# A change to a kernel

A Trainium2 kernel in raw Bass. Each change is traced through the code before it is run; then its result is given, and at the end why.

## The inputs

From the reference program:

~~~python
D_MODEL = 1024
BATCH = 1
SEQ = 1024
DEPTH = 1
HEAD_DIM = 64
RET_HEADS = 8
NSA_Q_HEADS = 8
NSA_KV_HEADS = 2
NSA_GROUP = NSA_Q_HEADS // NSA_KV_HEADS
RET_WIDTH = RET_HEADS * HEAD_DIM
NSA_WIDTH = NSA_Q_HEADS * HEAD_DIM
MIX_WIDTH = RET_WIDTH + NSA_WIDTH
KV_WIDTH = NSA_KV_HEADS * HEAD_DIM
RET_CHUNK = 128
RET_THETA = 10000.0
ROPE_THETA = 500000.0
ROPE_DIM = HEAD_DIM // 4
CMP_BLOCK = 32
CMP_STRIDE = 16
CMP_HIDDEN = 256
SEL_BLOCK = 64
SEL_TOPK = 16
WINDOW = 512
NSA_QBLOCK = 64
N_BRANCH = 3
D_FF = 2816
CONV_WIDTH = 3
PLE_DIM = 256
EPS = 1e-6
IN_SIZES = [RET_WIDTH, RET_WIDTH, RET_WIDTH, RET_WIDTH,
            NSA_WIDTH,
            KV_WIDTH, KV_WIDTH, KV_WIDTH, KV_WIDTH, KV_WIDTH, KV_WIDTH,
            NSA_Q_HEADS * N_BRANCH]
IN_WIDTH = int(sum(IN_SIZES))
IN_SPLITS = [int(v) for v in np.cumsum(IN_SIZES)[:-1]]
kernel_name = 'hymba_retnet_nsa_convffn_ple'
_drawn_inputs = setup_inputs
def setup_inputs(seed: int = 0) -> dict:
    key = jax.random.key(seed)
    ks = jax.random.split(key, 24)
    nrm = lambda k, shape, s: jax.random.normal(k, shape, jnp.float32) * s
    L = DEPTH
    inp = {}
    inp['x'] = nrm(ks[0], (BATCH, SEQ, D_MODEL), 1.0)
    inp['p'] = nrm(ks[1], (DEPTH, BATCH, SEQ, PLE_DIM), 1.0)
    offset = jax.random.randint(ks[2], (BATCH, 1), 0, 4096, dtype=jnp.int32)
    inp['positions'] = offset + jnp.arange(SEQ, dtype=jnp.int32)[None, :]
    inp['norm_mix_w'] = 1.0 + nrm(ks[3], (L, D_MODEL), 0.02)
    inp['w_in'] = nrm(ks[4], (L, D_MODEL, IN_WIDTH), D_MODEL ** -0.5)
    inp['ret_gn_w'] = 1.0 + nrm(ks[5], (L, RET_WIDTH), 0.02)
    inp['cmp_pos'] = nrm(ks[6], (L, CMP_BLOCK, HEAD_DIM), 0.02)
    inp['cmp_k_w1'] = nrm(ks[7], (L, CMP_BLOCK * HEAD_DIM, CMP_HIDDEN), (CMP_BLOCK * HEAD_DIM) ** -0.5)
    inp['cmp_k_w2'] = nrm(ks[8], (L, CMP_HIDDEN, HEAD_DIM), CMP_HIDDEN ** -0.5)
    inp['cmp_v_w1'] = nrm(ks[9], (L, CMP_BLOCK * HEAD_DIM, CMP_HIDDEN), (CMP_BLOCK * HEAD_DIM) ** -0.5)
    inp['cmp_v_w2'] = nrm(ks[10], (L, CMP_HIDDEN, HEAD_DIM), CMP_HIDDEN ** -0.5)
    inp['w_out'] = nrm(ks[11], (L, MIX_WIDTH, D_MODEL), MIX_WIDTH ** -0.5)
    inp['norm_ffn_w'] = 1.0 + nrm(ks[12], (L, D_MODEL), 0.02)
    inp['ffn_w_up'] = nrm(ks[13], (L, D_MODEL, 2 * D_FF), D_MODEL ** -0.5)
    inp['ffn_conv_w'] = nrm(ks[14], (L, CONV_WIDTH, D_FF), CONV_WIDTH ** -0.5)
    inp['ffn_conv_b'] = nrm(ks[15], (L, D_FF), 0.01)
    inp['ffn_w_down'] = nrm(ks[16], (L, D_FF, D_MODEL), D_FF ** -0.5)
    inp['ple_w'] = nrm(ks[17], (L, PLE_DIM, D_MODEL), PLE_DIM ** -0.5)
    inp['ple_gate_w'] = nrm(ks[18], (L, D_MODEL, D_MODEL), D_MODEL ** -0.5)
    inp['final_norm_w'] = 1.0 + nrm(ks[19], (D_MODEL,), 0.02)
    return inp
def setup_inputs(seed=0):
    import zlib
    import numpy as np
    out = dict(_drawn_inputs(seed))
    spreads = {}
    factors = {'norm_mix_w': 3.512,
     'ret_gn_w': 6.956,
     'cmp_pos': 57.99,
     'norm_ffn_w': 11.945,
     'ffn_conv_b': 32.301,
     'final_norm_w': 22.845,
     'p': 8.0,
     'ple_w': 8.0,
     'ple_gate_w': 8.0}
    for name, (base, spread) in spreads.items():
        noise = np.random.default_rng([zlib.crc32(name.encode()), seed]).standard_normal(out[name].shape)
        drawn = base * np.exp(spread * noise) if base else spread * noise
        out[name] = __import__('jax').numpy.asarray(drawn.astype(out[name].dtype))
    for name, factor in factors.items():
        out[name] = (out[name] * factor).astype(out[name].dtype)
    return out
~~~

## The kernel

This version passes the check below. Parts that the changes do not touch are left out, as marked.

~~~python
from contextlib import ExitStack
import numpy as np
import concourse.bass as bass
from concourse import mybir
ALU = mybir.AluOpType
ACT = mybir.ActivationFunctionType
AX_X = mybir.AxisListType.X
F32 = mybir.dt.float32
F32R = mybir.dt.float32r
BF16 = mybir.dt.bfloat16
I32 = mybir.dt.int32
P = 128
S = 1024
D = 1024
NT = S // P
NK = D // P
HD = 64
RH = 8
QH = 8
G = 2
RG = QH // G
CMP_BLOCK, CMP_STRIDE, CMP_HID = 32, 16, 256
NCMP = (S - CMP_BLOCK) // CMP_STRIDE + 1
CJ = CMP_BLOCK // 2
WIN_T = 4
# ... lines 26 to 46 left out
C_KD = C_DT + RH * P
C_QD = C_KD + RH
C_CD = C_QD + RH
C_INV = C_CD + RH
C_HALF = C_INV + NA
C_N = C_HALF + NT
def constants():
# ... lines 54 to 58 left out
    n = np.arange(NCMP)[None, None, :]
    t = np.arange(NT)[None, :, None] * P + np.arange(P)[:, None, None]
    cm = np.zeros((P, NT, HD))
    cm[:, :, :NCMP] = np.where(n * CMP_STRIDE + CMP_BLOCK - 1 <= t, 0.0, MASKED)
    c[:, C_CMP:C_CMP + NT * HD] = cm.reshape(P, -1)
    log_g = np.log1p(-np.exp2(-5.0 - np.arange(RH)))
    for h in range(RH):
# ... lines 66 to 69 left out
    for at, half, theta in ((0, ROPE_R, 10000.0), (ROPE_R, ROPE_N, 500000.0)):
# ... lines 71 to 83 left out
        self.nc, self.at = nc, at
    def put(self, name, shape, dt):
        size = {BF16: 2}.get(dt, 4) * int(np.prod(shape[1:]))
        t = self.nc.alloc_sbuf_tensor_at(name, shape, dt, offset=self.at)
        self.at += (size + 127) // 128 * 128
        return t
def build(nc, xt, x, pt, pos, cst_d, wmix_d, wffn_d, gnw, w_in, cpos, ck_w1, ck_w2, cv_w1, cv_w2,
          w_out, w_up, conv_d, w_down, ple_w, ple_gw, fnw, out):
    proj_d = nc.dram_tensor("proj_d", [S, 6 * CH + 2 * P], F32, **DBG).ap()
    reto_d = nc.dram_tensor("reto_d", [S, RH * HD], F32, **DBG).ap()
    ctx = ExitStack()
    with ctx:
# ... lines 96 to 99 left out
        ps = ctx.enter_context(nc.psum_tensor("ps", [P, 8, 512], F32))
# ... lines 101 to 103 left out
        ident_b = base.put("ident_b", [P, P], BF16)
# ... lines 105 to 109 left out
        cmp_b = masks_b[:, 2 * P:].rearrange("p (t n) -> p t n", t=NT)
        START = base.at
        r1 = Region(nc, START)
        xth = r1.put("xth", [P, NK, S], F32R)
        xtl = r1.put("xtl", [P, NK, S], F32R)
# ... lines 115 to 119 left out
        NST = 3
# ... lines 121 to 129 left out
        gnb = r1.put("gnb", [P, RH * HD], F32)
# ... lines 131 to 134 left out
        q2 = r.put("q2", [P, RH, 2, HD], F32R)
        k2 = r.put("k2", [P, RH, 2, HD], F32R)
        kd = r.put("kd", [P, RH, HD], F32)
        kdh = r.put("kdh", [P, RH, 2, HD], F32R)
        kdl = r.put("kdl", [P, RH, 2, HD], F32R)
        vh_at = r.at
        vh = r.put("vh", [P, RH, HD], F32R)
        vl = r.put("vl", [P, RH, HD], F32R)
# ... lines 143 to 148 left out
        stf = r.put("stf", [P, RH, HD], F32)
        stt = r.put("stt", [P, RH, HD], F32)
        sh = r.put("sh", [P, RH, HD], F32R)
        sl = r.put("sl", [P, RH, HD], F32R)
        oc_at = r.at
        oc = r.put("oc", [P, RH, HD], F32)
        osq = r.put("osq", [P, RH, HD], F32)
        oout = r.put("oout", [P, RH, HD], F32)
        gst = r.put("gst", [P, 4, RH], F32)
        r = Region(nc, ret_at)
        xraw = r.put("xraw", [P, NK, S], F32)
        xsq = r.put("xsq", [P, 2, CH], F32)
        xacc = r.put("xacc", [P, S], F32)
        assert r.at <= r1.at + 44 * 1024
        r = Region(nc, ret_at)
        posi = nc.alloc_sbuf_tensor_at("posi", [P, NT], I32, offset=r1.at + 44 * 1024)
        ang_r = Region(nc, r1.at + 44 * 1024 + 64)
        posf = ang_r.put("posf", [P, NT], F32)
        ang = ang_r.put("ang", [P, NT, NA], F32)
        turns = ang_r.put("turns", [P, NT, NA], F32)
        red = ang_r.put("red", [P, NT, NA], F32)
        red2 = ang_r.put("red2", [P, NT, NA], F32)
        ones = ang_r.put("ones", [P, 1], F32)
        a = Region(nc, START)
        nsah = a.put("nsah", [P, 4, S], F32R)
        nsal = a.put("nsal", [P, 4, S], F32R)
# ... lines 175 to 184 stand in the diff
        prob = a.put("prob", [P, 2, RG, NPR], F32)
        NPT = 2
        pth = a.put("pth", [P, NPT, 512], F32R)
        ptl = a.put("ptl", [P, NPT, 512], F32R)
        NPW = 2
        ptw = a.put("ptw", [P, NPW, 512], F32)
        comb = a.put("comb", [P, 2, 2 * P], F32)
# ... lines 192 to 206 stand in the diff
        assert ret_at + NT * 2 * P * 4 <= q2_at
        b = Region(nc, q2_at)
        ksraw = b.put("ksraw", [P, NT, 2, P], F32)
        cvraw = nc.alloc_sbuf_tensor_at("cvraw", [P, 2, NPAIR, G, 2, HD], F32, offset=b.at)
        kspl = b.put("kspl", [P, 2, NT, G, 3, HD], F32R)
        assert b.at <= AQ_AT and b.at <= oc_at
        xw = nc.alloc_sbuf_tensor_at("xw", [P, 2 * NK, S], F32, offset=START)
        KTW = 2 * HD + 2
        b = Region(nc, rop_at)
        kT = b.put("kT", [P, 2, 8, KTW], F32)
        assert b.at <= rstd_at
        b = Region(nc, wraw_at + 2 * RG * HD * 4)
        chidT = b.put("chidT", [P, 2, 2, G * NCMP], F32)
        cw2 = b.put("cw2", [P, 2, 2, HD], F32)
        cposb = b.put("cposb", [P, CJ], F32)
        hb = b.put("hb", [P, 2, 2], F32)
        warm = b.put("warm", [P, 2], F32)
        assert b.at <= stage_at
        c2 = nc.alloc_sbuf_tensor_at("c2", [G * NCMP, 3 * HD], F32R, offset=rop_at + 8448)
        assert rop_at + 8448 + 3 * HD * 4 <= rstd_at
# ... lines 227 to 243 left out
        hth = f.put("hth", [P, NK, S], F32R)
        htl = f.put("htl", [P, NK, S], F32R)
# ... lines 246 to 255 left out
        gate = f.put("gate", [P, S + 2], F32)
        taps = f.put("taps", [P, 2, 4], F32)
        act_ = f.put("act_", [P, S], F32)
        FFA_AT = f.at
        ffa = f.put("ffa", [P, S], F32)
        ffh = f.put("ffh", [P, 2, S], F32R)
        ffl = f.put("ffl", [P, 2, S], F32R)
# ... lines 263 to 295 left out
        peh = g.put("peh", [P, NP_, S], F32R)
        peraw = nc.alloc_sbuf_tensor_at("peraw", [P, NP_, S], F32, offset=g.at)
        pel = g.put("pel", [P, NP_, S], F32R)
# ... lines 299 to 309 left out
        red_done, sin_done = sem("red_done"), sem("sin_done")
# ... lines 311 to 370 left out
        KSTEPS = [(br, g_, q4) for br in range(2) for g_ in range(G) for q4 in range(2)]
# ... lines 372 to 376 left out
        qk_done, nb_done, exp_done, norm_done, pv_done = (
            sem("qk_done"), sem("nb_done"), sem("exp_done"), sem("norm_done"), sem("pv_done"))
        csub_done, CSUB0, cexp_done, CEXP0 = q2h_done, NT, k2h_done, NT
# ... lines 380 to 397 left out
        NV = NT * G
        def key_tiles(v):
            t = v // G
            w0 = max(0, t - WIN_T)
            return ([(0, j, j * P, P) for j in range(t + 1)]
                    + [(1, j, S + (j - w0) * P, P) for j in range(w0, t + 1)]
                    + [(2, 0, S + (WIN_T + 1) * P, NCMP)])
        def plan_attention():
            per = 2 * RG
            slots = [[] for _ in range(per * (NV + 1) + 3)]
            for v in range(NV):
# ... lines 409 to 422 left out
                if v + 1 < NV:
# ... lines 424 to 454 left out
        TURN_AFTER = {n + 2: closes(n) for n in range(OPS - 2) if closes(n) is not None}
# ... lines 456 to 463 left out
        OW_SLOTS = {2 * RG * NV + 4 + i: n for n, i in enumerate((1, 3, 4))}
# ... lines 465 to 475 left out
        def _(sp):
# ... lines 477 to 517 left out
            for i, col in enumerate((0, 3)):
                at = 5 * CH + col * P
                for g_ in range(G):
                    for b_ in range(2):
                        src = proj_d[:, at + g_ * HD:at + (g_ + 1) * HD].rearrange("(t p b) d -> b p t d", p=P, b=2)[b_]
                        sp.dma_start(cvraw[:, i, :, g_, b_], src).then_inc(cvraw_in, 16)
# ... lines 524 to 534 left out
            def load_q(v):
                if v >= 2:
                    sp.wait_ge(aql_done, v - 1)
                t, g_ = divmod(v, G)
                at = 4 * CH + g_ * RG * HD
                sp.dma_start(aqr[:, v % 2], proj_d[t * P:(t + 1) * P, at:at + RG * HD]).then_inc(aqr_in[v % 2], 16)
            def load_ret(t):
                if t >= 2:
                    sp.wait_ge(tr_full, turns_of["turn_ret", t - 2] + 1)
                sp.dma_start(aro[:, t % 2], reto_d[t * P:(t + 1) * P, :]).then_inc(aro_in[t % 2], 16)
# ... lines 545 to 551 left out
            for v in range(2, NV):
# ... lines 553 to 559 left out
            sp.wait_ge(tr_full, turns_of["turn_p", NV - 2, len(key_tiles(NV - 2)) - 1] + 1)
            for i in range(3):
                load_ow(i)
            sp.wait_ge(qk_done, 2 * RG * NV)
# ... lines 564 to 567 left out
            sp.wait_ge(nsal_done, NV)
            sp.dma_start(wfb[:], wffn_d.partition_broadcast(P)).then_inc(wfb_in, 16)
            def ffn_load(f, u, q, first):
                for i in range(2):
                    if first:
                        sp.wait_ge(exp_done, 2 * RG * NV)
                    else:
                        sp.wait_ge(wul_done, 2 * f + i - 1)
                    sp.dma_start(wuraw[:, i], w_up[bass.ds(f, 1), :, i * NK * P:(i + 1) * NK * P]
                                 .rearrange("o p (k n) -> p (o k) n", n=2 * P)).then_inc(wu_in[i], 16)
                if first:
# ... lines 579 to 581 left out
                sp.dma_start(wdraw[:], w_down[bass.ds(f, 1)].rearrange("o p n -> p (o n)")).then_inc(wd_in, 16)
                if q is not None:
                    sp.wait_ge(conv_done, f - 1)
                sp.dma_start(taps[:, u], conv_d[bass.ds(f, 1)].rearrange("o p n -> p (o n)")).then_inc(taps_in[u], 16)
# ... lines 586 to 610 left out
        def _(pool):
# ... lines 612 to 639 left out
            def ret_norm(r):
                pool.wait_ge(var_done, r + 1)
                nc.gpsimd.tensor_tensor(gst[:, 3], gst[:, 2], cst[:, C_HALF:C_HALF + RH], ALU.pow).then_inc(orstd_done, 1)
# ... lines 643 to 664 left out
        def _(act):
# ... lines 666 to 693 left out
            def evac(s):
# ... lines 695 to 701 left out
                src, dst, by = ps[:, proj_bank(s), :], stage[:, s % NST, :], rstd[:, t:t + 1]
                if c in (4, 5):
                    nc.scalar.activation(dst, src, ACT.Copy, scale=by).then_inc(copy_ev, 1)
                elif c == 2:
                    nc.scalar.activation(dst, src, ACT.Copy, scale=by).then_inc(act_ev, 1)
                elif c == 3:
                    nc.scalar.activation(dst, src, ACT.Silu, scale=by).then_inc(act_ev, 1)
                else:
                    nc.scalar.activation(dst[:, 0:2 * P], src[:, 0:2 * P], ACT.Copy, scale=by)
                    nc.scalar.activation(gates[:, t].rearrange("p a b -> p (a b)"), src[:, 2 * P:2 * P + 3 * QH],
                                         ACT.Sigmoid, scale=by).then_inc(act_ev, 1)
            def heads(i):
                return rin[:, i].rearrange("p (a d) -> p a d", a=RH)
# ... lines 715 to 730 left out
            def kd_high(r):
# ... lines 732 to 736 left out
                nc.scalar.activation(kdh[:], bc(kd[:].rearrange("p a (o d) -> p a o d", o=1), [P, RH, 2, HD]),
# ... lines 738 to 775 left out
            def kT_copy(i):
                act.wait_ge(kt_done, i + 1)
                for g_ in range(G):
                    ins = nc.scalar.activation(kT[:, i, :, g_ * HD:(g_ + 1) * HD],
                                               ps[:, 2 + 2 * i + g_, :].rearrange("p (m b) -> p b m", b=8), ACT.Copy)
# ... lines 781 to 785 left out
            for s in range(NS + 1):
                for k in range(NK):
                    if k == 0 and s >= 1:
                        evac(s - 1)
                    if s < NS and (j := slice_at(s, k)) is not None:
# ... lines 791 to 800 left out
            def gelu(i):
                act.wait_ge(hb_done, HB0 + i + 1)
                for half in range(2):
                    at = half * (KTW - 1)
                    src = ps[:, 6 + i, at:at + 2 * HD].rearrange("p (g n) -> p g n", g=G)[:, :, 0:NCMP]
# ... lines 806 to 808 left out
            def k_copy(e):
                br, g_, q4 = KSTEPS[e]
                act.wait_ge(kk_done, e + 1)
                nc.scalar.activation(aks[:, br, g_, q4 * 512:(q4 + 1) * 512], ps[:, kk_bank(e), :], ACT.Copy).then_inc(aks_done, 1)
# ... lines 813 to 816 left out
                    act.wait_ge(tr_full, turns_of["turn_q", v - 1] + 1)
                nc.scalar.activation(aq2[:, :, 0], aqr[:, v % 2].rearrange("p (r d) -> p r d", r=RG), ACT.Copy,
                                     scale=SCALE).then_inc(aqh_done, 1)
            def q_turned(st):
                v = st[1]
                act.wait_ge(tr_full, turns_of[st] + 1)
                if v >= 2:
                    act.wait_ge(qk_done, 2 * RG * (v - 1))
                nc.scalar.activation(aqt[:, v % 2], ps[:, turn_bank(st), :], ACT.Copy).then_inc(tr_h, 1)
            def exponentials(v, i):
                n, t = 2 * RG * v + i, v // G
                r_, br = divmod(i, 2)
                act.wait_ge(nb_done, n + 1)
                if v >= 2:
                    act.wait_ge(tr_full, turns_of["turn_p", v - 2, len(key_tiles(v - 2)) - 1] + 1)
                s_, pr = ps[:, 2 * br:2 * br + 2, :].rearrange("p a n -> p (a n)"), prob[:, v % 2, r_]
                m, q = n % 4, n // 2 % 4
                if br == 0:
                    nc.scalar.activation(pr[:, 0:(t + 1) * P], s_[:, 0:(t + 1) * P], ACT.Exp, bias=nb[:, m:m + 1],
# ... lines 836 to 847 stand in the diff
            def p_high(st):
                at = place_of[st]
                w = key_tiles(st[1])[st[2]][3]
                act.wait_ge(tr_full, turns_of[st] + 1)
                if freed_by[st]:
                    act.wait_ge(pv_done, freed_by[st])
                to = ptw[0:w, at] if whole(st) else pth[0:w, at]
                nc.scalar.activation(to, ps[0:w, turn_bank(st), :], ACT.Copy).then_inc(tr_h, 1)
            def ret_high(st):
                t = st[1]
                act.wait_ge(tr_full, turns_of[st] + 1)
                nc.scalar.activation(reth[:, :, t * P:(t + 1) * P], ps[:, turn_bank(st), :].rearrange("p (k n) -> p k n", k=4),
                                     ACT.Copy).then_inc(tr_h, 1)
            def ow_high(i):
                ow_in(act, i)
                nc.scalar.activation(owh[i][:], owraw[i][:], ACT.Copy).then_inc(owh_done, 1)
            def swap(st):
                v = st[1]
                act.wait_ge(pv_done, outs_of[v, len(key_tiles(v)) - 1] + 1)
# ... lines 867 to 872 left out
            def nsa_high(st):
                v = st[1]
                t, g_ = divmod(v, G)
                act.wait_ge(csum_done, v + 1)
                nc.scalar.activation(nsah[:, 2 * g_:2 * g_ + 2, t * P:(t + 1) * P],
# ... lines 878 to 888 left out
            for part in (0, 2):
                ins = nc.scalar.activation(c2[:, part * HD:(part + 1) * HD], ps[0:G * NCMP, 1, 0:HD], ACT.Copy)
# ... lines 891 to 895 left out
            nc.scalar.activation(ckx[:, 0:G * NCMP], ps[:, 6, 0:G * NCMP], ACT.Copy).then_inc(ckx_done, 1)
# ... lines 897 to 900 left out
            nc.scalar.activation(cv2[:, :, 0:HD], ps[0:NCMP, 1, P:2 * P].rearrange("p (g d) -> p g d", g=G), ACT.Copy) \
                .then_inc(cvh_done, 1)
            for n, slot in enumerate(slots):
# ... lines 904 to 906 left out
                if n < 2 * RG * NV:
# ... lines 908 to 921 left out
            def wu_high(f, u, first):
                for i in range(2):
                    act.wait_ge(wu_in[i], 16 * f + 16)
                    if i == 0 and not first:
# ... lines 926 to 930 left out
            for n in range(OPS):
                if closes(n) is not None:
# ... lines 933 to 936 left out
            def wd_high(f, u, first):
                act.wait_ge(wd_in, 16 * f + 16)
                if not first:
# ... lines 940 to 949 left out
            def ffn_act(f, u, q, first, last=False):
                if first == 0:
                    act.wait_ge(op_done, OPS)
                if not last:
                    wu_high(f + 1, 1 - u, first == 0)
# ... lines 955 to 957 left out
                if first != 0:
                    act.wait_ge(conv_done, f)
                nc.scalar.activation(gate[:, 2:S + 2], ps[:, 0:2, :].rearrange("p a n -> p (a n)"), ACT.Copy).then_inc(gate_ev, 1)
                act.wait_ge(gate_ev, f + 1)
                act.wait_ge(taps_in[u], 16 * q + 16)
                if first != 0:
                    act.wait_ge(ffa_done, f)
                nc.scalar.activation(act_[:], gate[:, 2:S + 2], ACT.Identity, scale=taps[:, u, 2:3],
# ... lines 966 to 969 left out
                if first is None:
                    act.wait_ge(dn_done, OPS * f - OPS)
                nc.scalar.activation(ffh[:, u], ffa[:], ACT.Copy).then_inc(ffh_done, 1)
                if not last:
                    wd_high(f + 1, 1 - u, first == 0)
# ... lines 975 to 981 left out
            ffn_act(NF - 1, 1, NF // 2 - 1, None, last=True)
# ... lines 983 to 1016 left out
        def _(pe):
            def product(out, wts, xs, start, stop):
                (wh_, wl_), (xh_, xl_) = wts, xs
                first = nc.tensor.matmul(out, wh_, xh_, start=start, stop=False)
                nc.tensor.matmul(out, wh_, xl_, start=False, stop=False)
                return first, nc.tensor.matmul(out, wl_, xh_, start=False, stop=stop)
            def transpose_r(out, in_):
                return nc.tensor.transpose(out.bitcast(F32R), in_, ident_r[:])
            def project(s, k):
# ... lines 1026 to 1041 left out
                first, last = product(ps[:, proj_bank(s), 0:n], (xth[:, k, tok], xtl[:, k, tok]),
                                      (wh[:, j % RW, 0:n], wl[:, j % RW, 0:n]), k == 0, k == NK - 1)
                if (t == NT - 1 and k > 0) or (t == 0 and k == 0 and s > 0):
                    first.then_inc(w_used, 1)
                if k == NK - 1:
                    last.then_inc(pj_done, 1)
# ... lines 1048 to 1097 left out
            def state_sum(r, hd):
# ... lines 1099 to 1108 left out
                if hd == RH - 1:
# ... lines 1110 to 1122 left out
            def turn_kc(i):
# ... lines 1124 to 1130 left out
                for g_ in range(G):
                    for q in range(NPAIR):
                        mm = transpose_f(ps[:, 2 + 2 * i + g_, q * P:(q + 1) * P], cvraw[:, i, q, g_].rearrange("p b d -> p (b d)"))
# ... lines 1134 to 1175 left out
            def k_turn(e):
                br, g_, q4 = KSTEPS[e]
                pe.wait_ge(kl_done, br + 1)
                pe.wait_ge(khx_done, br + 1)
# ... lines 1180 to 1182 left out
                for x in range(2):
                    for i in range(4):
                        mm = transpose_r(ps[:, kk_bank(e) + x, i * P:(i + 1) * P],
                                         kspl[:, br, 4 * q4 + i, g_, x:x + 2].rearrange("p a d -> p (a d)"))
# ... lines 1187 to 1202 left out
            for j in range(2):
                mm = nc.tensor.matmul(ps[0:G * NCMP, 1, 0:HD], chidT[:, 0, j], cw2[:, 0, j], start=(j == 0), stop=(j == 1))
# ... lines 1205 to 1210 left out
            for x in range(2):
                mm = nc.tensor.transpose(ps[:, 6 * x, 0:G * NCMP].bitcast(F32R), c2[:, x * HD:(x + 2) * HD],
                                         ident_r[0:G * NCMP, 0:G * NCMP])
            mm.then_inc(ckt_done, 1)
            def turn_free(st):
                n = turns_of[st] - NTR
                if n >= 0:
                    if turn_list[n][0] == "turn_q" or whole(turn_list[n]):
                        pe.wait_ge(tr_h, n + 1)
                    else:
                        pe.wait_ge(tr_l, low_of(n + 1))
            def q_turn(st):
                pe.wait_ge(aql_done, st[1] + 1)
                turn_free(st)
                for i in range(RG):
                    mm = transpose_r(ps[:, turn_bank(st), i * P:(i + 1) * P], aq2[:, i].rearrange("p a d -> p (a d)"))
                mm.then_inc(tr_full, 1)
            def qk(v, i):
                n, (t, g_), (r_, br) = 2 * RG * v + i, divmod(v, G), divmod(i, 2)
# ... lines 1230 to 1265 stand in the diff
                mm.then_inc(tr_full, 1)
            def pv(st):
                v, j = st[1:]
                tiles = key_tiles(v)
                br, kt, _, w = tiles[j]
                turn, g_ = ("turn_p", v, j), v % G
                at = place_of[turn]
                if whole(turn):
                    pe.wait_ge(tr_h, turns_of[turn] + 1)
                else:
                    pe.wait_ge(tr_l, low_of(turns_of[turn] + 1))
                if j == 0 and v:
                    pe.wait_ge(csum_done, v)
                elif j == 0:
                    pe.wait_ge(kl_done, 4)
                    pe.wait_ge(cvl_done, CVL0 + 1)
                vals = cv2[:, g_] if br == 2 else av2[:, br, kt, g_]
                out_ = ps[:, 7, :]
                first, last = j == 0, j == len(tiles) - 1
                if whole(turn):
                    mm = nc.tensor.matmul(out_, vals.bitcast(F32), ptw[0:w, at], start=first, stop=last)
                else:
                    nc.tensor.matmul(out_, vals, pth[0:w, at], start=first, stop=False)
                    mm = nc.tensor.matmul(out_, vals, ptl[0:w, at], start=False, stop=last)
                mm.then_inc(pv_done, 1)
            def ret_turn(st):
# ... lines 1292 to 1294 left out
                for k in range(4):
                    mm = transpose_f(ps[:, turn_bank(st), k * P:(k + 1) * P], aro[:, t % 2, k * P:(k + 1) * P])
# ... lines 1297 to 1303 left out
            for g_ in range(G):
                for j in range(2):
                    mm = nc.tensor.matmul(ps[0:NCMP, 1, P + g_ * HD:P + (g_ + 1) * HD],
                                          chidT[:, 1, j, g_ * NCMP:(g_ + 1) * NCMP], cw2[:, 1, j], start=(j == 0), stop=(j == 1))
# ... lines 1308 to 1312 left out
            for n, slot in enumerate(slots):
                for st in slot:
                    {"turn_q": q_turn, "turn_p": p_turn, "output": pv, "turn_ret": ret_turn}.get(st[0], skip)(st)
                if n + 1 < 2 * RG * NV:
                    qk(*divmod(n + 1, 2 * RG))
            def out_product(n, k):
# ... lines 1319 to 1323 left out
                _, last = product(ps[:, unit_bank(n), :], (hi[:, k % 4, tok], lo[:, k % 4, tok]),
                                  (owh[i][:, a], owl[i][:, a]), k == 0, k == NK - 1)
                if k == NK - 1:
                    last.then_inc(op_done, 1)
# ... lines 1328 to 1339 left out
            pe.wait_ge(exp_done, 2 * RG * NV)
# ... lines 1341 to 1345 left out
            pe.wait_ge(csum_done, NV)
# ... lines 1347 to 1364 left out
            def up(f, u, part, between=None):
                for k in range(NK):
# ... lines 1367 to 1376 left out
                    if between is not None:
                        between(2 * k)
                        between(2 * k + 1)
            def down(f, u, o_, first):
# ... lines 1381 to 1384 left out
                if not first or o_ >= 4:
# ... lines 1386 to 1389 left out
            def ffn_pe(f, u, first):
# ... lines 1391 to 1393 left out
                up(f, u, 1, lambda o_: down(f, 1 - u, o_, first == 1))
# ... lines 1395 to 1458 left out
            for n in range(OPS):
# ... lines 1460 to 1469 left out
                for k in range(NK):
# ... lines 1471 to 1473 left out
                    _, last = product(ps[:, 2 + n % 2, :], (hi[:, k], lo[:, k]), (gwh[i][:, a_], gwl[i][:, a_]), k == 0, k == NK - 1)
                last.then_inc(pg_done, 1)
        @block.vector
        def _(dve):
# ... lines 1478 to 1492 left out
            def split_x(half, k):
# ... lines 1494 to 1496 left out
                nc.vector.scalar_tensor_tensor(xtl[:, k, tok], xraw[:, k, tok], wmix[:, k:k + 1], xth[:, k, tok].bitcast(F32),
                                               ALU.mult, ALU.subtract).then_inc(xl_done, 1)
# ... lines 1499 to 1507 left out
            def mean_square(half):
                tt = slice(half * NT // 2, (half + 1) * NT // 2)
                dve.wait_ge(ss_done, half + 1)
                nc.vector.tensor_scalar(ms[:, tt], ps[:, 6 + half, 0:NT // 2], 1.0 / D, EPS, ALU.mult, ALU.add).then_inc(ms_done, 1)
# ... lines 1512 to 1525 left out
            chain(nc.vector.tensor_tensor(ang[:], bc(posf[:].rearrange("p (t o) -> p t o", o=1), [P, NT, NA]),
                                          bc(cst[:, C_INV:C_INV + NA].rearrange("p (o a) -> p o a", o=1), [P, NT, NA]),
                                          ALU.mult))
            chain(nc.vector.tensor_scalar(turns[:], ang[:], 1.0 / (2 * np.pi), MAGIC, ALU.mult, ALU.add))
            chain(nc.vector.tensor_scalar(turns[:], turns[:], -MAGIC, None, ALU.add))
            for part in two_pi_parts():
                chain(nc.vector.scalar_tensor_tensor(ang[:], turns[:], -part, ang[:], ALU.mult, ALU.add))
# ... lines 1533 to 1535 left out
            chain(nc.vector.scalar_tensor_tensor(red2[:], red[:], -1.0, red[:], ALU.mult, ALU.max))
            nc.vector.tensor_scalar(red2[:], red2[:], -1.0, np.pi / 2, ALU.mult, ALU.add).then_inc(red_done, 1)
            dve.wait_ge(rstd_done, 2)
            dve.wait_ge(sin_done, 2)
            for i in range(2):
                chain(nc.vector.tensor_tensor(tab[:, i], tab[:, i], bc(rstd[:].rearrange("p (t o) -> p t o", o=1), [P, NT, NA]),
                                              ALU.mult))
            chain(nc.vector.tensor_scalar(tab[:, 2:4], tab[:, 0:2], SCALE, None, ALU.mult))
            def rope(s, src, dst, heads, half, cs):
# ... lines 1545 to 1551 left out
                nc.vector.tensor_tensor(A[:, :, 0], x1, wide(cos), ALU.mult)
                nc.vector.tensor_tensor(A[:, :, 1], x2, wide(cos), ALU.mult)
                nc.vector.tensor_tensor(B[:, :, 0], x2, wide(sin), ALU.mult)
                nc.vector.tensor_tensor(B[:, :, 1], x1, wide(sin), ALU.mult).then_inc(dve_rd, 1)
# ... lines 1556 to 1558 left out
            def evac(s):
# ... lines 1560 to 1568 left out
                if c < 2:
                    v = lambda ap: ap.rearrange("p (a d) -> p a d", d=HD)
                    rope(s, v(src), v(dst), RH, ROPE_R, (tab[:, 2 * c, t, 0:ROPE_R], tab[:, 2 * c + 1, t, 0:ROPE_R]))
# ... lines 1572 to 1576 left out
            def heads(i):
                return rin[:, i].rearrange("p (a d) -> p a d", a=RH)
            def per_head(at, n=HD):
                return bc(cst[:, at:at + RH].rearrange("p (a o) -> p a o", o=1), [P, RH, n])
# ... lines 1581 to 1589 left out
            def k_decay(r):
# ... lines 1591 to 1593 left out
                nc.vector.tensor_tensor(kd[:], heads(1), per_head(C_KD), ALU.mult).then_inc(kd_done, 1)
            def kd_low(r):
# ... lines 1596 to 1598 left out
                nc.vector.tensor_tensor(kdl[:], bc(kd[:].rearrange("p a (o d) -> p a o d", o=1), [P, RH, 2, HD]),
# ... lines 1600 to 1606 left out
            def decay(r, f):
# ... lines 1608 to 1611 left out
                nc.vector.tensor_tensor(sd[:].rearrange("p a d -> p (a d)"), ps[:, 4, :],
                                        cst[:, C_DT + 4 * f * P:C_DT + 4 * (f + 1) * P], ALU.mult).then_inc(sd_done, 1)
# ... lines 1614 to 1617 left out
            def state(r):
# ... lines 1619 to 1621 left out
                kv = ps[:, 5, :].rearrange("p (a d) -> p a d", a=RH)
                if r == 0:
                    nc.vector.tensor_copy(stf[:], kv).then_inc(st_done, 1)
                else:
                    dve.wait_ge(sl_done, r)
                    chain(nc.vector.tensor_tensor(stt[:], stf[:], per_head(C_CD), ALU.mult))
# ... lines 1628 to 1633 left out
            def o_read(r):
                dve.wait_ge(in_done, 2 * r + 2)
                intra = ps[:, 7, :].rearrange("p (a d) -> p a d", a=RH)
                if r:
                    dve.wait_ge(oout_done, r)
                    dve.wait_ge(cr_done, 2 * r)
                    chain(nc.vector.tensor_tensor(osq[:], ps[:, 6, :].rearrange("p (a d) -> p a d", a=RH),
                                                  per_head(C_QD), ALU.mult))
# ... lines 1642 to 1644 left out
            def o_center(r):
                dve.wait_ge(oread, r + 1)
                chain(nc.vector.reduce_sum(gst[:, 0], oc[:], AX_X))
                chain(nc.vector.tensor_scalar(gst[:, 1], gst[:, 0], 1.0 / HD, None, ALU.mult))
                nc.vector.tensor_tensor(oc[:], oc[:], bc(gst[:, 1].rearrange("p (a o) -> p a o", o=1), [P, RH, HD]),
                                        ALU.subtract).then_inc(osub_done, 1)
            def o_var(r):
                dve.wait_ge(osq_done, r + 1)
                chain(nc.vector.reduce_sum(gst[:, 0], osq[:], AX_X))
                nc.vector.tensor_scalar(gst[:, 2], gst[:, 0], 1.0 / HD, EPS, ALU.mult, ALU.add).then_inc(var_done, 1)
            def o_out(r):
# ... lines 1656 to 1659 left out
                chain(nc.vector.tensor_tensor(oc[:], oc[:], bc(gst[:, 3].rearrange("p (a o) -> p a o", o=1), [P, RH, HD]),
                                              ALU.mult))
                chain(nc.vector.tensor_tensor(oc[:], oc[:], gnb[:].rearrange("p (a d) -> p a d", a=RH), ALU.mult))
                nc.vector.tensor_tensor(oout[:], oc[:], heads(3), ALU.mult).then_inc(oout_done, 1)
# ... lines 1664 to 1668 left out
            for s in range(NS + 1):
                for k in range(NK):
                    if k == 0 and s >= 1:
                        evac(s - 1)
                    if s == 2 * NT and k == 1:
                        nc.vector.tensor_copy(ident_b[:], ident_f)
                        nc.vector.tensor_copy(masks_b[:], cst[:, C_DIAG:C_DT])
                    if s < NS and (j := slice_at(s, k)) is not None:
# ... lines 1677 to 1689 left out
            def hidden_bias(i):
                dve.wait_ge(hid_done, i + 1)
                src = ps[:, 6 + i, 0:2 * (KTW - 1)].rearrange("p (b n) -> p b n", b=2)[:, :, KTW - 2]
                nc.vector.tensor_copy(hb[:, i], src).then_inc(hb_done, 1)
            def k_swapped(e):
                br, g_, q4 = KSTEPS[e]
                dve.wait_ge(kk_done, e + 1)
                nc.vector.tensor_copy(akx[:, br, g_, q4 * 512:(q4 + 1) * 512], ps[:, kk_bank(e) + 1, :]).then_inc(akx_done, 1)
            def q_split_low(st):
                v = st[1]
                dve.wait_ge(aqh_done, v + 1)
                nc.vector.scalar_tensor_tensor(aq2[:, :, 1], aqr[:, v % 2].rearrange("p (r d) -> p r d", r=RG), SCALE,
                                               aq2[:, :, 0].bitcast(F32), ALU.mult, ALU.subtract).then_inc(aql_done, 1)
            def row_max(v, i):
                n, t, br = 2 * RG * v + i, v // G, i % 2
                dve.wait_ge(qk_done, n + 1)
                m = n % 4
                s_ = ps[:, 2 * br:2 * br + 2, :].rearrange("p a n -> p (a n)")
                if br == 0:
# ... lines 1709 to 1715 stand in the diff
                scores = s_[:, 5 * P:5 * P + RG * HD].rearrange("p (r n) -> p r n", r=RG)[:, :, 0:NCMP]
                maximum = mark(nc.vector.reduce_max(c_[:, C_MAX], scores, AX_X, negate=True))
                nc.vector.reduce_max(nb[:, m:m + 1], s_[:, 0:w], AX_X, negate=True).then_inc(nb_done, 1)
                dve.wait_ge(dve_chain, maximum)
                chain(nc.vector.tensor_scalar(c_[:, C_BIAS], c_[:, C_MAX], -FLOOR * SCALE, None, ALU.min))
                if v:
                    dve.wait_ge(cexp_done, CEXP0 + v)
                nc.vector.tensor_tensor(csub[:, :, 0:NCMP], scores, bc(c_[:, C_BIAS].rearrange("p (r o) -> p r o", o=1), [P, RG, NCMP]),
                                        ALU.add).then_inc(csub_done, 1)
            def invert_sum(v, r_):
                n = RG * v + r_
                dve.wait_ge(exp_done, 2 * n + 2)
                return mark(nc.vector.reciprocal(rd[:, n % 4], den[:, n % 4]))
            def cmp_tiles(v):
                at = S + (WIN_T + 1) * P
                return prob[:, v % 2, :, at:at + NCMP]
            def cmp_guard(v):
                c_ = cmpst[:, v % 2]
                dve.wait_ge(cexp_done, CEXP0 + v + 1)
                chain(nc.vector.reduce_sum(c_[:, C_DEN], cmp_tiles(v), AX_X))
                return mark(nc.vector.tensor_scalar(c_[:, C_DEN], c_[:, C_DEN], 1e-30, None, ALU.max))
            def cmp_invert(v, guarded):
                c_ = cmpst[:, v % 2]
                dve.wait_ge(dve_chain, guarded)
                return mark(nc.vector.reciprocal(c_[:, C_RD], c_[:, C_DEN]))
            def cmp_scale(v, inverted):
                c_, (t, g_) = cmpst[:, v % 2], divmod(v, G)
                dve.wait_ge(dve_chain, inverted)
                return mark(nc.vector.tensor_tensor(c_[:, C_BY], c_[:, C_RD], gates[:, t, g_ * RG:(g_ + 1) * RG, 0], ALU.mult))
# ... lines 1745 to 1751 stand in the diff
                dve.wait_ge(dve_chain, inverted)
                p_ = prob[:, v % 2, r_, 0:(t + 1) * P]
                nc.vector.tensor_scalar(p_, p_, rd[:, n % 4, 0:1], gates[:, t, hd, 1:2], ALU.mult, ALU.mult).then_inc(norm_done, 1)
            def normalize_win(v, r_):
                n, (t, g_) = RG * v + r_, divmod(v, G)
                hd = g_ * RG + r_
                p_ = prob[:, v % 2, r_, S:S + (t - max(0, t - WIN_T) + 1) * P]
                nc.vector.tensor_scalar(p_, p_, rd[:, n % 4, 1:2], gates[:, t, hd, 2:3], ALU.mult, ALU.mult).then_inc(norm_done, 1)
            def p_low(st):
                at = place_of[st]
                w = key_tiles(st[1])[st[2]][3]
                dve.wait_ge(tr_h, turns_of[st] + 1)
                low(ptl[0:w, at], ps[0:w, turn_bank(st), :], pth[0:w, at]).then_inc(tr_l, 1)
            def ret_low(st):
                t = st[1]
                dve.wait_ge(tr_h, turns_of[st] + 1)
                tok = slice(t * P, (t + 1) * P)
                low(retl[:, :, tok], ps[:, turn_bank(st), :].rearrange("p (k n) -> p k n", k=4), reth[:, :, tok]).then_inc(tr_l, 1)
            def add_parts(st):
# ... lines 1771 to 1778 left out
            def nsa_low(st):
                v = st[1]
                t, g_ = divmod(v, G)
# ... lines 1782 to 1784 left out
                low(nsal[:, 2 * g_:2 * g_ + 2, tok], c_[:, 1], nsah[:, 2 * g_:2 * g_ + 2, tok]).then_inc(nsal_done, 1)
# ... lines 1786 to 1796 left out
                low(av2[:, i, :, :, HD:], gd(vraw[:, :, i]), av2[:, i, :, :, 0:HD]).then_inc(kl_done, 1)
            dve.wait_ge(ckh_done, 1)
            low(c2[:, HD:2 * HD], ps[0:G * NCMP, 1, 0:HD], c2[:, 0:HD]).then_inc(ckl_done, 1)
            for c_ in (cks, ckx):
                nc.vector.memset(c_[:, G * NCMP:].bitcast(F32), 0.0)
            for e in range(4, 6):
                k_swapped(e)
            hidden_bias(1)
            dve.wait_ge(ckt_done, 1)
            nc.vector.tensor_copy(cks[:, 0:G * NCMP], ps[:, 0, 0:G * NCMP]).then_inc(cks_done, 1)
            for e in range(6, 8):
                k_swapped(e)
            dve.wait_ge(cvh_done, CVH0 + 1)
            low(cv2[:, :, HD:], ps[0:NCMP, 1, P:2 * P].rearrange("p (g d) -> p g d", g=G), cv2[:, :, 0:HD]).then_inc(cvl_done, 1)
            for n, slot in enumerate(slots):
                lows = [st for st in slot if st[0] in ("turn_p", "turn_ret") and not whole(st)]
                behind = n // 2 - 1
                due = 0 <= behind < RG * NV
                if n < 2 * RG * NV:
                    row_max(*divmod(n, 2 * RG))
# ... lines 1817 to 1835 stand in the diff
                if n in OW_SLOTS:
                    ow_low(OW_SLOTS[n])
            def stream_ms(t):
                dve.wait_ge(hsq_done, t + 1)
                nc.vector.tensor_scalar(hst[:, 1, t:t + 1], hst[:, 0, t:t + 1], 1.0 / D, EPS, ALU.mult, ALU.add).then_inc(hms_done, 1)
            def stream_norm(t):
                dve.wait_ge(hrs_done, t + 1)
                nc.vector.scalar_tensor_tensor(hs[:, t % 2], h[:, t], hst[:, 2, t:t + 1], wfb[:], ALU.mult, ALU.mult).then_inc(hs_done, 1)
            def out_add(n):
                t, half = UNITS[n]
                dve.wait_ge(op_done, n + 1)
                hh = h[:, t, half * CH:(half + 1) * CH]
                nc.vector.tensor_tensor(hh, hh, ps[:, unit_bank(n), :], ALU.add).then_inc(op_add, 1)
            def ht_low(t):
                tok = slice(t * P, (t + 1) * P)
                for q in range(2):
                    e = 2 * t + q
                    dve.wait_ge(ht_h, e + 1)
                    low(htl[:, 4 * q:4 * q + 4, tok], ps[:, ht_bank(e), :].rearrange("p (k n) -> p k n", k=4),
# ... lines 1855 to 1864 left out
            for n in range(OPS):
                out_add(n)
                if closes(n) is not None:
# ... lines 1868 to 1887 left out
            def ffn_dve(f, u, q, first, last=False):
                if not last:
# ... lines 1890 to 1893 left out
                nc.vector.scalar_tensor_tensor(act_[:], gate[:, 1:S + 1], taps[:, u, 1:2], act_[:], ALU.mult, ALU.add).then_inc(conv_mid, 1)
                dve.wait_ge(conv_mid, f + 1)
                nc.vector.scalar_tensor_tensor(act_[:], gate[:, 0:S], taps[:, u, 0:1], act_[:], ALU.mult, ALU.add).then_inc(conv_done, 1)
                if first != 0 and not last:
# ... lines 1898 to 1901 left out
                if first != 0:
                    dve.wait_ge(ffl_done, f)
                nc.vector.tensor_tensor(ffa[:], act_[:], ps[:, 2:4, :].rearrange("p a n -> p (a n)"), ALU.mult).then_inc(ffa_done, 1)
                dve.wait_ge(ffh_done, f + 1)
                low(ffl[:, u], ffa[:], ffh[:, u]).then_inc(ffl_done, 1)
                if not last:
# ... lines 1908 to 1916 left out
            ffn_dve(NF - 1, 1, NF // 2 - 1, None, last=True)
# ... lines 1918 to 1930 left out
            def final_norm(t, cols):
# ... lines 1932 to 1934 left out
                nc.vector.scalar_tensor_tensor(ost[:, t % 2, cols], h[:, t, cols], fst[:, 3, t:t + 1], fwb[:, cols],
                                               ALU.mult, ALU.mult).then_inc(fin_done, 1)
# ... lines 1937 to 1943 left out
            for n in range(OPS):
# ... lines 1945 to 1950 left out
                nc.vector.tensor_tensor(pmul[:, n % 2], sig[:, n % 2], ps[:, n % 2, :], ALU.mult).then_inc(pmul_done, 1)
# ... lines 1952 to 1958 left out
def laid_out(i):
# ... lines 1960 to 1963 left out
    o = 4 * RH * HD
# ... lines 1965 to 1978 left out
def kernel(**inputs):
# ... lines 1980 to 1986 left out
    out = nc.dram_tensor("out", [S, D], F32, kind="ExternalOutput").ap()
    build(nc, **args, out=out)
    r = run_bass_kernel_spmd(nc, [arrays], core_ids=[0])
    return r.results[0]["out"].reshape(1, S, D)
~~~

## The check

Each version is built for the chip and then run in the instruction-level simulator with its race detector on. The run must end, and the outputs must be finite and agree with the reference within bounds. A version can fail by a data race, a semaphore race, a deadlock, NaN or inf, wrong values, a read of memory that it has not written, or a refusal by the build. The simulator fills memory that was never written with NaN and refuses most reads of bytes that still belong to an earlier tile.

## Change 1, to the kernel above

~~~diff
--- before.py
+++ after.py
@@ -175,10 +175,18 @@
         reth = a.put("reth", [P, 4, S], F32R)
         retl = a.put("retl", [P, 4, S], F32R)
         OUT_AT = a.at
-        aks = a.put("aks", [P, 2, G, S], F32R)
-        akx = a.put("akx", [P, 2, G, S], F32R)
+        CK = 2 * G * S
+        keys_s = a.put("keys_s", [P, CK + 3 * HD], F32R)
+        keys_x = a.put("keys_x", [P, CK + 3 * HD], F32R)
+        aks, akx = (k_[:, 0:CK].rearrange("p (b g n) -> p b g n", b=2, g=G) for k_ in (keys_s, keys_x))
+        cks, ckx = keys_s[:, CK:], keys_x[:, CK:]
         av2 = a.put("av2", [P, 2, NT, G, 2 * HD], F32R)
-        aro = a.put("aro", [P, 2, RH * HD], F32)
+        csub = a.put("csub", [P, RG, HD], F32)
+        cv2 = a.put("cv2", [NCMP, G, 2 * HD], F32R)
+        nb = a.put("nb", [P, 4], F32)
+        den = a.put("den", [P, 4, 2], F32)
+        rd = a.put("rd", [P, 4, 2], F32)
+        a.put("spare", [P, 32], F32)
         aqr = a.put("aqr", [P, 2, RG * HD], F32)
         PROB_AT = a.at
         NPR = S + (WIN_T + 1) * P + HD
@@ -192,15 +200,9 @@
         AQ_AT = a.at
         aq2 = a.put("aq2", [P, RG, 2, HD], F32R)
         aqt = a.put("aqt", [P, 2, 512], F32R)
-        cks = a.put("cks", [P, G * NCMP + 2], F32R)
-        ckx = a.put("ckx", [P, G * NCMP + 2], F32R)
-        cv2 = a.put("cv2", [NCMP, G, 2 * HD], F32R)
-        nb = a.put("nb", [P, 4], F32)
-        den = a.put("den", [P, 4, 2], F32)
-        rd = a.put("rd", [P, 4, 2], F32)
         cmpst = a.put("cmpst", [P, 2, 5, RG], F32)
         C_MAX, C_BIAS, C_DEN, C_RD, C_BY = range(5)
-        csub = a.put("csub", [P, RG, HD], F32)
+        aro = a.put("aro", [P, 2, RH * HD], F32)
         assert a.at <= 229344, a.at
         NPAIR = S // P // 2
         vraw = nc.alloc_sbuf_tensor_at("vraw", [P, NT, 2, P], F32, offset=ret_at)
@@ -836,12 +838,12 @@
                                          accum_out=den[:, q, 0:1]).then_inc(exp_done, 1)
                 else:
                     w = (t - max(0, t - WIN_T) + 1) * P
-                    if i == 1 and t >= WIN_T:
+                    if i == 2 * RG - 1 and t >= WIN_T:
                         act.wait_ge(csub_done, CSUB0 + v + 1)
                     ins = nc.scalar.activation(pr[:, S:S + w], s_[:, 0:w], ACT.Exp, bias=nb[:, m:m + 1],
                                                accum_out=den[:, q, 1:2])
                     ins.then_inc(exp_done, 1)
-                    if i == 1:
+                    if i == 2 * RG - 1:
                         act.wait_ge(csub_done, CSUB0 + v + 1)
                         at = S + (WIN_T + 1) * P
                         nc.scalar.activation(prob[:, v % 2, :, at:at + NCMP], csub[:, :, 0:NCMP], ACT.Exp).then_inc(cexp_done, 1)
@@ -1230,36 +1232,46 @@
                 pe.wait_ge(tr_h, turns_of["turn_q", v] + 1)
                 if n >= 2:
                     pe.wait_ge(exp_done, n - 1)
-                if i == 3:
-                    pe.wait_ge(csub_done, CSUB0 + v + 1)
+                if i == 1 and v:
+                    pe.wait_ge(csub_done, CSUB0 + v)
                 q_ = aqt[:, v % 2, r_ * P:(r_ + 1) * P]
                 w0 = 0 if br == 0 else max(0, t - WIN_T)
                 width = (t + 1 - w0) * P
+                c0 = P + r_ * HD
                 for c in range(0, width, 512):
                     w = min(512, width - c)
                     bank = 2 * br + c // 512
                     at = w0 * P + c
-                    nc.tensor.matmul(ps[:, bank, 0:w], q_, aks[:, br, g_, at:at + w], start=True, stop=False)
+                    joint = br and c
                     masks = []
                     if br and t >= WIN_T and c == 0:
                         masks.append((0, far_b))
                     if c + w == width:
                         masks.append((w - P, diag_b))
-                    mm = nc.tensor.matmul(ps[:, bank, 0:w], q_, akx[:, br, g_, at:at + w], start=False, stop=not masks)
+                    if joint:
+                        two = ps[:, 3:5, :].rearrange("p a n -> p (a n)")[:, 0:2 * c0].rearrange("p (b n) -> p b n", b=2)[:, :, 0:P]
+                        first = (G + g_) * S + at
+                        gap = CK + g_ * NCMP - first
+                        for k_ in (keys_s, keys_x):
+                            pair = bass.AP(k_, first, [[CK + 3 * HD, P], [gap, 2], [1, P]])
+                            mm = nc.tensor.matmul(two, q_, pair, start=k_ is keys_s, stop=False)
+                    else:
+                        nc.tensor.matmul(ps[:, bank, 0:w], q_, aks[:, br, g_, at:at + w], start=True, stop=False)
+                        mm = nc.tensor.matmul(ps[:, bank, 0:w], q_, akx[:, br, g_, at:at + w], start=False, stop=not masks)
                     for m, (off, mask) in enumerate(masks):
-                        mm = nc.tensor.matmul(ps[:, bank, off:off + P], ident_b[:], mask, start=False, stop=(m == len(masks) - 1))
-                if i == 1:
-                    for head in range(RG):
-                        qc = aqt[:, v % 2, head * P:(head + 1) * P]
-                        sc_ = ps[:, 3, P + head * HD:P + (head + 1) * HD]
-                        nc.tensor.matmul(sc_, qc, cks[:, g_ * NCMP:g_ * NCMP + HD], start=True, stop=False)
-                        nc.tensor.matmul(sc_, qc, ckx[:, g_ * NCMP:g_ * NCMP + HD], start=False, stop=False)
-                        mm = nc.tensor.matmul(sc_, ident_b[:], cmp_b[:, t], start=False, stop=True)
+                        last = m == len(masks) - 1 and not joint
+                        mm = nc.tensor.matmul(ps[:, bank, off:off + P], ident_b[:], mask, start=False, stop=last)
+                if br:
+                    sc_ = ps[:, 3, c0:c0 + HD]
+                    if width <= 512:
+                        nc.tensor.matmul(sc_, q_, cks[:, g_ * NCMP:g_ * NCMP + HD], start=True, stop=False)
+                        nc.tensor.matmul(sc_, q_, ckx[:, g_ * NCMP:g_ * NCMP + HD], start=False, stop=False)
+                    mm = nc.tensor.matmul(sc_, ident_b[:], cmp_b[:, t], start=False, stop=True)
                 mm.then_inc(qk_done, 1)
             def p_turn(st):
                 v, j = st[1:]
                 br, _, at, w = key_tiles(v)[j]
-                pe.wait_ge(norm_done, 2 * RG * (v + 1) - (br == 0))
+                pe.wait_ge(norm_done, (2 * RG + 1) * v + 2 * RG - 1 + br)
                 turn_free(st)
                 for r_ in range(RG):
                     mm = transpose_f(ps[0:w, turn_bank(st), r_ * P:(r_ + 1) * P], prob[:, v % 2, r_, at:at + w])
@@ -1709,7 +1721,7 @@
                     nc.vector.reduce_max(nb[:, m:m + 1], s_[:, 0:(t + 1) * P], AX_X, negate=True).then_inc(nb_done, 1)
                     return
                 w = (t - max(0, t - WIN_T) + 1) * P
-                if i > 1:
+                if i < 2 * RG - 1:
                     nc.vector.reduce_max(nb[:, m:m + 1], s_[:, 0:w], AX_X, negate=True).then_inc(nb_done, 1)
                     return
                 c_ = cmpst[:, v % 2]
@@ -1745,7 +1757,7 @@
             def cmp_normalize(v, scaled):
                 dve.wait_ge(dve_chain, scaled)
                 by = bc(cmpst[:, v % 2, C_BY].rearrange("p (r o) -> p r o", o=1), [P, RG, NCMP])
-                nc.vector.tensor_tensor(cmp_tiles(v), cmp_tiles(v), by, ALU.mult)
+                nc.vector.tensor_tensor(cmp_tiles(v), cmp_tiles(v), by, ALU.mult).then_inc(norm_done, 1)
             def normalize_sel(v, r_, inverted):
                 n, (t, g_) = RG * v + r_, divmod(v, G)
                 hd = g_ * RG + r_
@@ -1817,19 +1829,19 @@
                 if n % 2 == 0 and due:
                     v_, head = divmod(behind, RG)
                     inverted = invert_sum(v_, head)
-                    if head == 0:
+                    if head == RG - 1:
                         guarded = cmp_guard(v_)
                 for st in lows:
                     {"turn_p": p_low, "turn_ret": ret_low}[st[0]](st)
+                if n % (2 * RG) == 2 and 2 < n <= 2 * RG * NV + 2:
+                    cmp_normalize(n // (2 * RG) - 1, scaled)
                 if n % 2 == 0 and due:
                     normalize_sel(v_, head, inverted)
-                    if head == 1:
-                        cmp_normalize(v_, scaled)
                 if n % 2 == 1 and due:
-                    if head == 0:
+                    if head == RG - 1:
                         turned = cmp_invert(v_, guarded)
                     normalize_win(v_, head)
-                    if head == 0:
+                    if head == RG - 1:
                         scaled = cmp_scale(v_, turned)
                 for st in slot:
                     {"split_q": q_split_low, "sum": add_parts, "combine": nsa_low}.get(st[0], skip)(st)
~~~

### Trace

1. The diff, hunk by hunk.
 - Layout: `aks`/`akx`/`cks`/`ckx` become views of `keys_s` and `keys_x`. `csub`, `cv2`, `nb`, `den`, `rd` and a `spare` go before `aqr`; `aro` goes to the end.
 - ACT: the compressed exponential moves from `i == 1` to `i == 7`.
 - PE `qk`: the `csub_done` wait moves to `i == 1`. Each head makes its own compressed scores, in a two-block matmul when the window exceeds 512. `p_turn` counts 9 `norm_done` per v.
 - DVE: the compressed part of `row_max` moves to i = 7. `cmp_normalize` increments `norm_done` and runs at n%8 == 2; guard, invert and scale move to head 3.

2. Addresses in bytes. `CK` = 4096, so each key tensor is (4096+192)*4 = 17152, already a multiple of 128. Two make 34304 against 32768 before, so +1536. Then `csub` 1024, `cv2` 1024, and `nb`, `den`, `rd`, `spare` 128 each: 1536+1024+1024+512 = 4096, the size of the removed `aro`. Therefore `aqr`, `prob`, `pth`, `comb`, `aq2` and `aqt` keep their addresses, and so does `AQ_AT` in `assert b.at <= AQ_AT and b.at <= oc_at`.

3. Does the end still fit? After `aqt` (START + 196608) the old list took 512+512+1024+384+256+1024 = 3712; the new one takes 256+4096 = 4352. The end rises 640 to START + 200960, so START must be at most 28384. `base` is left out in part, so this total cannot be closed; growth is small.

4. Who else holds the moved bytes? `chidT` begins at `wraw_at + 2 * RG * HD * 4`, 2048 bytes on, which is the size of `aqr`; this suggests `aqr` sits on `wraw`, with the keys to `spare` on older projection buffers. Those are dead once the last projection is evacuated, and the small tensors are written after that. `aro` now lies past `aqt`, perhaps over retention buffers. Its source is `reto_d`, whose stores need `oout_done`, the end of the retention chain. The wait before the first `load_ret` and the later FFN aliases are on lines left out.

5. The two-block matmul. For t >= 4, width is 640, so c = 512, w = 128, bank 3. `c0` = 128, 192, 256, 320 for r_ = 0..3. `two` names columns 0..127 and c0..c0+127; at r_ = 3 that is 320..447, all inside bank 3 although the slice began as `3:5`. Output and moving operand are both [128, 2, 128], 256 columns. The source pattern steps by whole rows in dim 0; `first` = (2+g_)*1024+at matches `aks[:, 1, g_]`. The second block ends at CK+63+127 = CK+190 for g_ = 1, inside the 4288-element row. It is not a cross-partition step: the Trainium skill says later dims run along the partition, as intended here.

6. Are all 128 compressed columns written? `cks`/`ckx` columns 0..125 come from the copies under `cks_done` and `ckx_done`. `nc.vector.memset(c_[:, G * NCMP:].bitcast(F32), 0.0)` now covers 126..191, since `c_` is the extended view. No unwritten byte is read.

7. Does a later head damage an earlier one? Each block spills 64 columns, into the next head's slot: r_ = 0 writes 128..255, r_ = 1 then overwrites 192..319. The order is 0, 1, 2, 3, so final scores at 128..383 belong to their heads; 384..447 is read by nobody. `start` clears the bank's written bits but not data, as the Trainium skill's PSUM page states. Finished heads remain, and the mask matmuls follow their own head's start, so they add. For t < 4, `cks` with start, `ckx`, then `cmp_b` is the same sequence in bank 3.

8. Bank 3 collisions. `qk` n waits `exp_done >= n - 1`, so exponential n-2, the prior head of that branch, has ended, and its `row_max` before it. At i = 7, DVE reads scores until `csub_done`. ACT waits for that when t >= 4; at t < 4 it reads only up to 512 columns, bank 2. The next v's i = 0 uses banks 0 and 1; its i = 1 waits `CSUB0 + v`, the increment of v-1. For v = 0 no earlier scores exist. The removed i == 3 wait is unneeded, as no DVE score read occurs before i = 7.

9. `norm_done`. Per v the DVE order is sel0, win0, ..., sel3 (n = 8v+8), win3 (8v+9), cmp (8v+10, before the next v's sel0). The total is 9v+7 after sel3, +8 after win3, +9 after cmp. `p_turn` waits (9)v + 7 + br: exactly these. First v: 7, 8, 9; v = 7: 70, 71, 72; last v = 15: 142, 143, 144. The last cmp falls at n = 130, allowed by `n <= 2 * RG * NV + 2`, and 139 slots exist.

10. Names in order: `guarded` is set at 8v+8, `turned` and `scaled` at 8v+9, `scaled` used at 8v+10. `cmp_guard(v)` waits cexp of v, issued by ACT at slot 8v+7, before anything of slot 8v+8. `csub` reuse at v+1 waits `CEXP0 + v`. The per-v totals of both semaphores are unchanged.

11. Could the late cmp normalisation deadlock? At slot 8v+10 DVE runs `lows` first. A non-whole turn of the compressed tile in that slot, or any compressed turn in an earlier one that holds up `qk`, would close a cycle. The old code already normalised sel3 after the lows of 8v+8 and win3 after those of 8v+9, so non-whole window turns had to be at 8v+10 or later. The compressed tile is last in `key_tiles`, after both others even for t = 0. One turn per slot would put it at 8v+11, which is safe; the placement and `whole` are left out, so this is the residual risk.

12. Forecast. Counts, banks, written bytes and addresses close. The riskiest access is the two-block moving read with its spill into the next head's columns; it is closed by the memset of `c_[:, G * NCMP:]` and the head order. Left open are the hidden slot plan, aliases and the 640-byte growth, none showing a fault on the printed lines. A pass is expected.

Verdict before the run: it passes the check (chance of passing: 70 in 100).

### Result

The version passed the check. It also gave the right result on a Trainium2 chip.

## Why change 1 passed

A near version failed with a data race:

~~~text
RaceCondition: Single-core race (core 0)
WRITE(chidT_127) without proper synchronization with prior op WRITE(aqr_107) that updates aqr_in0 to 16, but this WRITE only waited on aqr_in0 >= 0. The prior op is SDMA packets on HWDGE queue of SP (qSPDynamicHW) engines 0,1,2,3,4,5,6,7,8,9,10,11,12,13,14,15 (#92 on engine 0).
Prior Instruction I-385 :  SP DMACopy out=[dt.float32@aqr_107_set:[[512, 128], [1, 256]]] in=[dt.float32@proj_d_set+2048:[[3328, 128], [1, 256]]] queue=qSPDynamicHW mode=Copy oob_is_err=True cce_op=AluOpType.bypass single_packet=False ant_dge_precooked=True  update:S[aqr_in0]+=16
[cut]
~~~

From that version to this one:

~~~diff
--- before.py
+++ after.py
@@ -182,5 +182,10 @@
         cks, ckx = keys_s[:, CK:], keys_x[:, CK:]
         av2 = a.put("av2", [P, 2, NT, G, 2 * HD], F32R)
-        aro = a.put("aro", [P, 2, RH * HD], F32)
+        csub = a.put("csub", [P, RG, HD], F32)
+        cv2 = a.put("cv2", [NCMP, G, 2 * HD], F32R)
+        nb = a.put("nb", [P, 4], F32)
+        den = a.put("den", [P, 4, 2], F32)
+        rd = a.put("rd", [P, 4, 2], F32)
+        a.put("spare", [P, 32], F32)
         aqr = a.put("aqr", [P, 2, RG * HD], F32)
         PROB_AT = a.at
@@ -196,11 +201,7 @@
         aq2 = a.put("aq2", [P, RG, 2, HD], F32R)
         aqt = a.put("aqt", [P, 2, 512], F32R)
-        cv2 = a.put("cv2", [NCMP, G, 2 * HD], F32R)
-        nb = a.put("nb", [P, 4], F32)
-        den = a.put("den", [P, 4, 2], F32)
-        rd = a.put("rd", [P, 4, 2], F32)
         cmpst = a.put("cmpst", [P, 2, 5, RG], F32)
         C_MAX, C_BIAS, C_DEN, C_RD, C_BY = range(5)
-        csub = a.put("csub", [P, RG, HD], F32)
+        aro = a.put("aro", [P, 2, RH * HD], F32)
         assert a.at <= 229344, a.at
         NPAIR = S // P // 2
@@ -1833,5 +1834,5 @@
                 for st in lows:
                     {"turn_p": p_low, "turn_ret": ret_low}[st[0]](st)
-                if n % (2 * RG) == 2 and n > 2:
+                if n % (2 * RG) == 2 and 2 < n <= 2 * RG * NV + 2:
                     cmp_normalize(n // (2 * RG) - 1, scaled)
                 if n % 2 == 0 and due:
~~~

The most fragile place is the byte address of `aqr`. `load_q(0)` prefetches into slot 0 early, while `chidT` begins at `wraw_at + 2 * RG * HD * 4`, 2048 bytes past `wraw_at`. `aqr` is also 2048 bytes, so it ends where `chidT` starts if it begins at `wraw_at` (likely; that line is not printed).

The merged key tensors grow by 1536 bytes. Removing `aro` (4096) and inserting `csub` 1024, `cv2` 1024 and `nb`, `den`, `rd`, `spare` at 128 each (2560) restores the offset: 1536 + 2560 = 4096.

The near version kept `aro` ahead of `aqr`, so `aqr` sat 1536 bytes higher. If `aqr` otherwise begins at `wraw_at`, slot 0 then covered 1536 to 2559 from there and overlapped `chidT` by 512 bytes; the message confirms an overlap, not its size. The message names this pair: a DMA write of `aqr` from `proj_d_set+2048` (4 * CH, the source of `load_q(0)`), then a write of `chidT` that "only waited on aqr_in0 >= 0". Here no wait was added; the bytes were separated.

The bound `n <= 2 * RG * NV + 2` also differs. Without it, slot 138 would call `cmp_normalize(16, scaled)`; the message does not speak of that, and its effect alone was not run.

The trace in hindsight. Step 2 decided it: 1536 + 2560 = 4096 keeps `aqr` in place, and step 4 places `chidT` 2048 bytes on. One detail is false: step 10 says that the reuse of `csub` at v+1 waits `CEXP0 + v`. The printed wait is `CEXP0 + v` for the current v, so at v+1 it is `CEXP0 + v + 1`, which covers the exponential of v; the conclusion stands. Step 12 named the two-block read as the riskiest access; the near run shows the `aqr` offset was at least as fragile. Steps 3, 4, 10 and 11 rested on left-out lines: START, the old buffers and the first `load_ret` wait, the slot of each exponential, and the turn placement ("One turn per slot" was a guess). The pass settles, for the simulator, the 640-byte growth, the new place of `aro` and the late compressed normalisation; the right result on the chip was reported separately.

To carry over. When hand-placed SBUF tensors are resized or reordered, add up the bytes ahead of every tensor that is filled by an early DMA, and compare its range with each tensor placed at a fixed offset over the same memory.
